# A change to a kernel

A Trainium2 kernel in raw Bass. Each change is traced through the code before it is run; then its result is given, and at the end why.

## The inputs

From the reference program:

~~~python
D_MODEL = 1024
BATCH = 1
SEQ = 512
DEPTH = 2
DEC_BATCH = 1
DEC_SEQ = 32
PAST_LEN = 1024
CHUNK = 64
Q_BLOCK = 128
N_MEM = 256
EPS = 1e-6
NEG_BIG = -1e30
EXP_CLIP = 80.0
FOX_HEADS = 8
FOX_DIM = 64
FOX_BIAS_INIT = 2.0
MLA_HEADS = 4
MLA_Q_RANK = 384
MLA_KV_RANK = 256
MLA_NOPE = 128
MLA_ROPE = 64
MLA_V = 128
ROPE_THETA = 10000.0
HG_HEADS = 4
HG_DK = 128
HG_DV = 128
X_HEADS = 4
X_DIM = 128
D_FF = 4 * D_MODEL
N_BRANCH = 3
BRANCH_W = 512
IN_SIZES = (FOX_HEADS * FOX_DIM, FOX_HEADS * FOX_DIM, FOX_HEADS * FOX_DIM, FOX_HEADS,
            MLA_Q_RANK, MLA_KV_RANK, MLA_ROPE,
            HG_HEADS * HG_DK, HG_HEADS * HG_DK, HG_HEADS * HG_DV, HG_HEADS * HG_DV,
            D_MODEL, D_MODEL, D_MODEL)
D_IN = sum(IN_SIZES)
kernel_name = 'hybrid_streaming_encoder_step'
~~~

The reference program's inputs, by name, type and shape:

~~~text
x_prompt: float32 [1, 512, 1024]
x_sample: float32 [1, 32, 1024]
cache_fox_k: float32 [2, 1, 1024, 8, 64]
cache_fox_v: float32 [2, 1, 1024, 8, 64]
cache_fox_logf: float32 [2, 1, 1024, 8]
cache_mla_ckv: float32 [2, 1, 1024, 256]
cache_mla_kpe: float32 [2, 1, 1024, 64]
state_hgrn: float32 [2, 1, 4, 128, 128]
cache_mem_k: float32 [2, 1, 256, 4, 128]
cache_mem_v: float32 [2, 1, 256, 4, 128]
mem_prompt: float32 [1, 256, 1024]
w_in: float32 [2, 1024, 7368]
b_fox: float32 [2, 8]
g_mla_q: float32 [2, 384]
w_mla_uq: float32 [2, 384, 768]
g_mla_kv: float32 [2, 256]
w_mla_ukv: float32 [2, 256, 1024]
g_hgrn_out: float32 [2, 128]
lb_hgrn: float32 [2, 512]
w_branch: float32 [2, 3, 512, 1024]
w_out: float32 [2, 1024, 1024]
w_xq: float32 [2, 1024, 512]
w_mem_k: float32 [2, 1024, 512]
w_mem_v: float32 [2, 1024, 512]
w_xo: float32 [2, 512, 1024]
w_up: float32 [2, 1024, 4096]
w_down: float32 [2, 4096, 1024]
g_norm: float32 [2, 6, 1024]
~~~

## The kernel

This version passes the check below. Parts that the changes do not touch are left out, as marked.

~~~python
from contextlib import ExitStack
import numpy as np
import concourse.bass as bass
from concourse import mybir
F32 = mybir.dt.float32
F32R = mybir.dt.float32r
U8 = mybir.dt.uint8
ALU = mybir.AluOpType
ACT = mybir.ActivationFunctionType
AX = mybir.AxisListType
P = 128
D_MODEL, SEQ, DEPTH, DEC_SEQ, PAST_LEN = 1024, 512, 2, 32, 1024
CHUNK, N_MEM, EPS, NEG_BIG, EXP_CLIP = 64, 256, 1e-6, -1e30, 80.0
FOX_HEADS, FOX_DIM = 8, 64
# ... lines 15 to 20 left out
NT = SEQ + DEC_SEQ
HALF = NT // 2
TB = SEQ // P
# ... lines 24 to 28 left out
CACHED = PAST_LEN + DEC_SEQ
RAW, SPLIT = 4, 2
MLP_GROUPS = D_FF // D_MODEL
C_FQ, C_FK, C_FV, C_FF = 0, 512, 1024, 1536
C_CQ = C_FF + FOX_HEADS
# ... lines 34 to 38 left out
K_ID, K_ONES, K_CAUSAL, K_CHUNK, K_SAMPLE, K_ROT = 0, 128, 256, 384, 512, 544
K_COS, K_SIN, K_RESET, K_SEL = 672, 672 + NT, 672 + 2 * NT, 672 + 3 * NT
K_HEAD = K_SEL + 256
K_END = K_HEAD + FOX_HEADS
V_NORM, V_CQ, V_CKV, V_HG, V_LB, V_ROWS = 0, 48, 51, 53, 54, 62
LEVELS = [64, 32, 16, 8, 4, 2, 1]
NL = len(LEVELS) + 1
LOW_ROWS = 32
BIG, SMALL = 2.0 ** 60, 2.0 ** -60
assert PAST_LEN % CHUNK == 0 and DEC_SEQ <= CHUNK
class Turns:
    def __init__(self):
        self.fills, self.uses, self.of = {}, {}, {}
    def add(self, bank, name, parts=1):
        assert name not in self.of, name
        fills, uses = self.fills.get(bank, 0), self.uses.get(bank, 0)
        self.fills[bank], self.uses[bank] = fills + parts, uses + 1
        self.of[name] = (bank, fills, uses, parts)
def weight_slots():
    s = []
    def w_in(col, n, name):
        s.extend(("w_in", 0, KT, col + P * i, P, [(name, i)]) for i in range(n))
    def branch(b):
        for j in range(KT // 2):
# ... lines 63 to 69 stand in the diff
    branch(1)
    w_in(C_HF, 4, "hf"), w_in(C_HG, 4, "hg"), w_in(C_HQ, 4, "hq"), w_in(C_HI, 4, "hi")
    branch(2)
    s.extend(("w_out", 0, KT, P * n, P, [("out", n)]) for n in range(KT))
    s.extend(("w_mem_k", 0, KT, P * n, P, [("memk", n)]) for n in range(4))
    s.extend(("w_mem_v", 0, KT, P * n, P, [("memv", n)]) for n in range(4))
    s.extend(("w_xq", 0, KT, P * n, P, [("xq", n)]) for n in range(4))
    s.extend(("w_xo", 0, 4, 256 * j, 256, [("xo", 2 * j), ("xo", 2 * j + 1)]) for j in range(4))
    for g in range(1):
        s.extend(("w_up", 0, KT, P * n, P, [("up", n)]) for n in range(KT))
        s.extend(("w_down", 0, KT, P * n, P, [("down", n)]) for n in range(KT))
    return s
SLOTS = weight_slots()
SLOT_OF = {name: n for n, s in enumerate(SLOTS) for name in s[5]}
MLP0 = SLOT_OF["up", 0]
MLP_N = 2 * KT
HG_STEP_U, HG_STEP_O = 0, 2
PREPARED = {
    "fox": {8 + 6 * j: ("foxs", 0, "KT", j) for j in range(4)},
    "mla": dict(zip((2, 4, 6, 8, 10, 12, 14, 16, 17), [("mlas", "ckvT", j) for j in range(4)] +
                    [("mlas", "kpeT", j) for j in range(2)] + [("mlas", "wukT", j) for j in range(2)] +
                    [("mlas", "qabs")])),
    "x": {4: ("xs", "KT", 0), 8: ("xs", "KT", 1)},
}
def prompt_units(heads, causal):
    return [(qb, h) for qb in range(TB) for h in range(heads)]
def plan_layer():
    t = Turns()
    count = {"g": 0, "t": 0}
    def gemm(*names):
        for n in names:
            t.add(f"G{count['g'] % 2}", n)
            count["g"] += 1
# ... lines 103 to 107 left out
    def tokens(kind):
        for tb in range(TB + 1):
            tr((kind, "tok", tb))
    def attention(kind, heads):
        n = TB * heads
        for i in range(n + 2):
            if i < n:
                t.add(f"A{i % 2}", (kind, "S", i))
            if 1 <= i <= n:
                gemm((kind, "PT", i - 1))
            if i >= 2 and (i - 2) % heads == 0:
                t.add("O", (kind, "O", (i - 2) // heads), heads)
            if i in PREPARED[kind]:
                t.add("T", PREPARED[kind][i])
    def sample(kind, banks=("A0", "A1", "T"), batches=3):
        for b in banks:
            t.add(b, (kind, "S", b))
        for j in range(batches):
            tr((kind, "PT", j))
        t.add("A0", (kind, "PV"))
    def to_features(kind):
        for f in range(4):
            tr((kind, "feat", f))
    def branch(b):
        for j in range(KT // 2):
# ... lines 133 to 144 stand in the diff
            t.add(b, (("foxs", g), "S", b))
        if g == 0:
            gemm(*[("foxs", 1, "KT", j) for j in range(4)])
        for j in range(3):
            tr((("foxs", g), "PT", j))
        t.add("A0", (("foxs", g), "PV"))
    to_features("fox")
    branch(0)
    gemm(*[("cq", n) for n in range(QT)])
    gemm(*[("ckv", n) for n in range(MT)], ("kpe", 0))
    stat(1), stat(2)
    t.add("A0", ("rot", 0, 0)), t.add("A1", ("rot", 0, 1))
    gemm(*[("qn", h) for h in range(4)], ("qpe", 0), ("qpe", 1))
    for j in (1, 2):
        t.add("A0", ("rot", j, 0)), t.add("A1", ("rot", j, 1))
    tokens("ckv")
    for h in range(4):
        gemm(("kn", h))
    for tb in range(TB):
        gemm(("vm", tb))
    attention("mla", MLA_HEADS)
    sample("mlas")
    t.add("A1", ("mlas", "o"))
    to_features("mla")
    branch(1)
    gemm(*[(k, n) for k in ("hf", "hg", "hq", "hi") for n in range(4)])
    tokens("hi")
# ... lines 172 to 220 left out
def hybrid_encoder(nc, A, O):
    with ExitStack() as ctx:
# ... lines 223 to 236 left out
        h_hi, h_lo = sb("h_hi", [P, KT, NT], F32R), sb("h_lo", [P, KT, NT], F32R)
# ... lines 238 to 253 left out
        M = alternatives(
            4 * RW,
            [("U", [P, KT, NT], F32)],
            [("fk_s", [DEC_SEQ, 512], F32), ("fo_tok", [P, TB, 512], F32), ("ncums", [FOX_HEADS, CACHED], F32),
             ("ncum_parts", [P, SEQ], F32R)])
        m_area = sb("m_area", [P, RW])
        R = alternatives(
# ... lines 261 to 264 left out
            [("fvT", [P, 4, NT], F32)],
# ... lines 266 to 270 left out
            [("hgap0", [P, 2176], F32), ("ho_tok", [P, TB, 512], F32), ("hsq", [P, HG_DIM], F32),
             ("hST", [P, TB, P], F32), ("hS0", [P, HG_HEADS, P], F32),
             ("hSf", [P, HG_HEADS, P], F32), ("hAT", [P, 2, TB, P], F32),
             ("hATs", [DEC_SEQ, 2, DEC_SEQ], F32), ("hkd", [P, NT], F32), ("hkdT", [P, TB, P], F32), ("hkdTs", [DEC_SEQ, P], F32),
# ... lines 275 to 279 left out
        S = alternatives(
            None,
            [("x_tok", [P, TB, D_MODEL], F32), ("xs_tok", [DEC_SEQ, D_MODEL], F32)],
            [("fq", [P, FOX_HEADS, NT], F32), ("fk", [P, 4, NT], F32), ("fv_tok", [P, TB, 512], F32),
             ("fv_s", [DEC_SEQ, 512], F32), ("fk_tok", [P, TB, 512], F32),
             ("foS", [P, 4, DEC_SEQ], F32), ("fq_new", [P, FOX_HEADS, DEC_SEQ], F32),
             ("flogT", [FOX_HEADS, NT], F32), ("flogf", [P, TB + 1, FOX_HEADS], F32), ("clogf", [P, CB, FOX_HEADS], F32)],
            [("ckv", [P, MT, NT], F32), ("wukv", [P, MT, 1024], F32),
             ("qn", [P, 4, NT], F32), ("qpe", [P, 2, NT], F32), ("kn", [P, 4, SEQ], F32),
             ("vm", [P, TB, 512], F32), ("ckv_s", [DEC_SEQ, 512], F32), ("moS", [P, 4, DEC_SEQ], F32),
# ... lines 290 to 297 left out
            [("hq", [P, 4, NT], F32), ("hf", [P, 4, NT], F32), ("hk", [P, 4, NT], F32), ("hg", [P, 4, NT], F32),
             ("hv", [P, TB, 512], F32), ("hv_s", [DEC_SEQ, 512], F32), ("ho_s", [DEC_SEQ, 512], F32),
             ("hE", [P, 2, NT], F32)],
            [("xq", [P, 4, NT], F32), ("mkT", [P, 4, N_MEM], F32), ("mvT", [P, 4, N_MEM], F32),
             ("mk_tok", [P, MB, 512], F32), ("mv_tok", [P, MB, 512], F32), ("xo_tok", [P, TB, 512], F32),
             ("xoS", [P, 4, DEC_SEQ], F32), ("xsK", [P, MB, 512], F32), ("xsV", [P, MB, 512], F32),
# ... lines 304 to 313 left out
        SCORES = psum[:, 4:7, :].rearrange("p a b -> p (a b)")
# ... lines 315 to 333 left out
        DMA = {n: sem("dma_" + n) for n in (
            "vecs", "state", "foxc", "wuq", "wukv", "mlac", "mem", "xsc", "clogf",
            "k_out", "v_out", "ckv_out", "mem_out", "out", "y_out")}
# ... lines 337 to 343 left out
        def filled(eng, name, part=None, t=plan, plus=0):
            bank, fills, _, parts = t.of[name]
            eng.wait_ge(FILLED[bank], fills + (parts if part is None else part) + plus)
        def emptied(eng, name, t=plan, plus=0):
            bank, _, uses, _ = t.of[name]
            eng.wait_ge(EMPTIED[bank], uses + 1 + plus)
# ... lines 350 to 360 left out
        def empty_sem(name, t=plan):
            return EMPTIED[t.of[name][0]]
        def both(tile):
            return tile.rearrange("p (a n) -> p a n", a=2)
        def g_tile(name, rows=P):
            return bank_of(name)[0:rows, :, 0:HALF]
# ... lines 367 to 380 left out
        SCALE = {"fox": 1.0, "mla": (MLA_NOPE + MLA_ROPE) ** -0.5, "x": X_DIM ** -0.5}
        SCALE[("foxs", 0)] = SCALE[("foxs", 1)] = 1.0
        SCALE["mlas"], SCALE["xs"] = SCALE["mla"], SCALE["x"]
        O_TOK = {"fox": M["fo_tok"], "mla": S["mo_tok"], "x": S["xo_tok"], "hg": R["ho_tok"]}
        O_S = {"fox": S["foS"], "mla": S["moS"], "x": S["xoS"]}
        r_hi, r_lo, U = R["r_hi"], R["r_lo"], M["U"]
# ... lines 387 to 391 left out
        def source(l, matrix, row, kt, col, cols):
            if matrix.startswith("w_branch"):
                w = A["w_branch"][bass.ds(l, 1), int(matrix[-1])]
            else:
                w = A["w_in" if matrix == "kpe" else matrix][bass.ds(l, 1)]
            w = w.rearrange("a r c -> (a r) c")
            return w[row if not isinstance(row, int) else slice(row, row + P * kt), col:col + cols] \
# ... lines 399 to 457 left out
        def level_view(tile, lv):
            w = 2 * LEVELS[lv]
            return tile[:, 0:SEQ if w > DEC_SEQ else NT].rearrange("p (b w) -> p b w", w=w)
# ... lines 461 to 484 left out
        def gemm(pe, name, hi, lo, cols=(0, NT), plus_s=0, plus_t=0, wait_h=None, kts=None, wait_r=None):
            s = SLOT_OF[name]
            _, _, kt, _, ccols, results = SLOTS[s]
            c = P * results.index(name)
            G = bank_free(pe, name, plus=plus_t)
            if c == 0:
                pe.wait_ge(weights_split, s + 1 + plus_s)
            whi = w_hi[:, s % SPLIT, :].rearrange("p (k c) -> p k c", k=kt)[:, :, c:c + P]
            wlo = w_lo[:, s % SPLIT, :].rearrange("p (k c) -> p k c", k=kt)[:, :, c:c + P]
            n = cols[1] - cols[0]
            parts = [(0, HALF), (HALF, NT)] if n == NT else [cols]
            order = [(k, a) for a in range(len(parts)) for k in range(kt)]
            if wait_h is not None or wait_r is not None:
                order = [(k, a) for k in range(kt) for a in range(len(parts))]
            for k, a in order:
                c0, c1 = parts[a]
                if a == 0 and wait_h is not None:
                    pe.wait_ge(h_lo_ready, wait_h + k + 1)
                if a == 0 and wait_r is not None:
                    pe.wait_ge(r_lo_ready, wait_r + (k + 1))
                dst = G[:, a, 0:c1 - c0]
                pe.matmul(dst, whi[:, k, :], hi[:, k, c0:c1], start=k == 0, stop=False)
                pe.matmul(dst, whi[:, k, :], lo[:, k, c0:c1], start=False, stop=False)
                last = pe.matmul(dst, wlo[:, k, :], hi[:, k, c0:c1], start=False, stop=k == kt - 1)
            last.then_inc(fill_sem(name), 1)
# ... lines 510 to 521 left out
        def tokens(pe, kind, tiles):
            for tb in range(TB + 1):
                c0, c1 = (P * tb, P * tb + P) if tb < TB else (SEQ, NT)
                bank = bank_free(pe, (kind, "tok", tb))
                at = 0
                for tile in tiles:
                    rows = tile.shape[0]
                    last = pe.transpose(bank[0:c1 - c0, at:at + rows], tile[:, c0:c1], ident[0:rows, 0:rows])
                    at += rows
                last.then_inc(fill_sem((kind, "tok", tb)), 1)
# ... lines 532 to 537 left out
                    scores(pe, qb, h, dst).then_inc(fill_sem((kind, "S", i)), 1)
# ... lines 539 to 561 left out
                bank = bank_free(pe, (kind, "PT", j))
                for tile, at in blocks:
                    cols = tile.shape[1]
                    last = pe.transpose(bank[0:cols, at:at + P], tile, ident)
                last.then_inc(fill_sem((kind, "PT", j)), 1)
            emptied(pe, (kind, "PT", (n_keys - 1) // 512))
        def to_features(pe, kind):
            emptied(pe, (kind, "O", TB - 1))
            for f in range(4):
                transposes(pe, (kind, "feat", f),
                           [(O_TOK[kind][:, tb, P * f:P * f + P], P * tb) for tb in range(TB)])
        def branch(pe, b):
            for n in range(0, KT, 2):
                gemm(pe, ("gate", b, n), h_hi, h_lo)
                gemm(pe, ("gate", b, n + 1), h_hi, h_lo)
                if n == 0 and b < 2:
                    emptied(pe, (("fox", "mla")[b], "feat", 3))
                elif n == 0:
                    pe.wait_ge(r_lo_ready, 4)
                gemm(pe, ("br", b, n), r_hi, r_lo)
                gemm(pe, ("br", b, n + 1), r_hi, r_lo)
        def fox_cached_v(g):
            return R["fVc"] if g == 0 else S["fk_tok"][:, :, :].rearrange("p a (b c) -> p (a b) c", b=2)
        def chunks(name_banks):
# ... lines 586 to 602 stand in the diff
                name = ("flogf", tb)
                pe.matmul(bank_free(pe, name)[0:c1 - c0, 0:FOX_HEADS], S["flogT"][:, c0:c1],
                          ident[0:FOX_HEADS, 0:FOX_HEADS], start=True, stop=True).then_inc(fill_sem(name), 1)
            pe.wait_ge(DMA["clogf"], 16)
            for j in range(2):
                name = ("clogf", j)
                bank = bank_free(pe, name)
                for b in range(4):
# ... lines 611 to 616 stand in the diff
                n = dst.shape[1]
                pe.matmul(dst, head_rows[:, h:h + 1].to_broadcast([P, P]), M["ncum_parts"][:, 0:n],
                          start=True, stop=True)
                return pe.matmul(dst, fq[:, h, P * qb:P * qb + P], fk[:, h // 2, 0:n],
                                 start=False, stop=True, skip_group_check=True)
            def cached_keys(name):
                _, g, _, j = name
                f, half = j // 2, j % 2
                if j == 0:
                    pe.wait_ge(DMA["foxc"], 48 + 16 * g)
                transposes(pe, name, [(R["fKc"][:, 4 * half + b, P * f:P * f + P], P * b) for b in range(4)])
            attention(pe, "fox", scores, lambda b, h: S["fv_tok"][:, b, 64 * h:64 * h + 64], FOX_DIM, cached_keys)
            for g in range(2):
                kind = ("foxs", g)
                for j in (2, 3):
                    emptied(pe, ("foxs", g, "KT", j))
                for bank, c0, c1 in chunks(("A0", "A1", "T")):
                    dst = bank_free(pe, (kind, "S", bank))
                    pe.matmul(dst[:, 0:c1 - c0], SEL[:, P * g:P * g + P], M["ncums"][:, c0:c1],
                              start=True, stop=True)
                    for f in range(2):
                        k = R["fKT"][:, f, c0:c1] if c0 < PAST_LEN else fk[:, 2 * g + f, SEQ:NT]
                        q = S["fq_new"][:, :, :].rearrange("p h n -> p (h n)")
                        q = q[:, 64 * (2 * g + f):64 * (2 * g + f) + 64]
                        last = pe.matmul(dst[64 * f:64 * f + 64, 0:c1 - c0], q, k,
                                         start=False, stop=True, skip_group_check=True)
                    last.then_inc(fill_sem((kind, "S", bank)), 1)
# ... lines 644 to 649 left out
                for f in range(2):
# ... lines 651 to 655 left out
                    last = pe.matmul(out, S["fv_s"][:, c:c + P], PTs[0:DEC_SEQ, CB, 64 * f:64 * f + 64],
# ... lines 657 to 665 left out
        def pe_mla(pe):
            ckv, kpe, wukv, qn, qpe = S["ckv"], R["kpe"], S["wukv"], S["qn"], S["qpe"]
            cq, kn, vm = S["cq"], S["kn"], S["vm"]
            for n in range(QT):
                gemm(pe, ("cq", n), h_hi, h_lo)
            for n in range(MT):
                gemm(pe, ("ckv", n), h_hi, h_lo)
            gemm(pe, ("kpe", 0), h_hi, h_lo)
# ... lines 674 to 679 left out
            for n in range(6):
                name = ("qn", n) if n < 4 else ("qpe", n - 4)
                G = bank_free(pe, name)
# ... lines 683 to 694 left out
            tokens(pe, "ckv", [ckv[:, 0, :], ckv[:, 1, :], kpe[0:MLA_ROPE, :]])
            pe.wait_ge(DMA["wukv"], 16)
            for h in range(4):
                G = bank_free(pe, ("kn", h))
# ... lines 699 to 702 left out
            for tb in range(TB):
                G = bank_free(pe, ("vm", tb))
# ... lines 705 to 750 left out
            for c in range(MT):
# ... lines 752 to 754 left out
                last = pe.matmul(dst[:, P * c:P * c + P], S["ckv_s"][:, P * c:P * c + P],
                                 S["msPT"][0:DEC_SEQ, CB, :], start=False, stop=True)
# ... lines 757 to 766 left out
        def pe_hgrn(pe):
            hq, lc, hk = S["hq"], S["hf"], S["hk"]
            for kind in ("hf", "hg", "hq", "hi"):
                for n in range(4):
                    gemm(pe, (kind, n), h_hi, h_lo)
            emptied(pe, ("hi", 3)), emptied(pe, ("hi", 2))
            tokens(pe, "hi", [R["hviT"][:, n, :] for n in range(4)])
            emptied(pe, ("hi", "tok", TB)), emptied(pe, ("hi", "tok", TB - 1))
            def products(h, lv):
                name = ("hgA", h, lv)
                G = bank_free(pe, name)
# ... lines 778 to 787 left out
                if diagonal or LEVELS[lv] < DEC_SEQ:
                    last = pe.matmul(G[0:DEC_SEQ, 1, 0:DEC_SEQ], k[:, SEQ:NT], q[:, SEQ:NT], start=True, stop=True)
# ... lines 790 to 800 left out
            def outputs(h):
# ... lines 802 to 815 left out
                pe.matmul(dst[0:DEC_SEQ, 0:P], R["hATs"][:, h % 2, :], S["hv_s"][:, P * h:P * h + P],
                          start=True, stop=False)
                pe.matmul(dst[0:DEC_SEQ, 0:P], R["hqd"][:, SEQ:NT], R["hS0"][:, h, :], start=False, stop=True) \
# ... lines 819 to 838 left out
        def pe_layer(pe):
# ... lines 840 to 851 left out
            for n in range(KT):
                if n % (KT // 2) == 0:
                    memory_transposes(4 * n // KT), memory_transposes(4 * n // KT + 1)
                gemm(pe, ("out", n), h_hi, h_lo, wait_h=KT if n == 0 else None)
# ... lines 856 to 863 left out
            gemm(pe, ("xq", 0), h_hi, h_lo, wait_h=2 * KT)
# ... lines 865 to 868 left out
            for n in range(1, 4):
                gemm(pe, ("xq", n), h_hi, h_lo)
# ... lines 871 to 901 left out
            with pe.Fori(0, MLP_GROUPS) as g:
                for n in range(KT):
                    gemm(pe, ("up", n), h_hi, h_lo, plus_s=g * MLP_N, plus_t=g * (MLP_N // 2),
# ... lines 905 to 909 left out
        def act_code():
            n = [0]
            def chain(ins):
                ins.then_inc(scalar_chain, 1)
                n[0] += 1
# ... lines 915 to 919 left out
            def rs_of(act, k, features):
                for a in range(2):
                    name = ("stat", k, a)
                    filled(act, name)
                    nc.scalar.activation(acc[:, a * HALF:(a + 1) * HALF], bank_of(name)[:, 0:HALF], ACT.Ln,
                                         bias=eps[:, 0:1], scale=1.0 / features).then_inc(empty_sem(name), 1)
                emptied(act, ("stat", k, 1)), emptied(act, ("stat", k, 0))
                exp(rs, acc, scale=-0.5).then_inc(rs_ready, 1)
            def h_high(act, base, tiles=range(KT)):
                for t in tiles:
                    act.wait_ge(h32_ready, base + t + 1)
                    copy(h_hi[:, t, :], sq[:, t, :]).then_inc(h_hi_ready, 1)
            def evacuate(act, name, out):
                filled(act, name)
                copy(out, g_tile(name, out.shape[0])).then_inc(empty_sem(name), 1)
            def square_and_keep(act, name, sq_tile, keep):
                filled(act, name)
                nc.scalar.activation(both(sq_tile), g_tile(name), ACT.Square).then_inc(square_ready, 1)
                copy(both(keep), g_tile(name)).then_inc(empty_sem(name), 1)
# ... lines 939 to 954 left out
            def attention(act, kind):
                units = prompt_units(HEADS[kind], kind != "x")
                for i in range(len(units) + 3):
                    if i < len(units):
# ... lines 959 to 962 left out
                        exp(eg[:, i % 2, 0:nk], bank_of((kind, "S", i))[:, 0:nk], bias=negmax[:, i:i + 1],
                            scale=SCALE[kind], accum_out=rsum[:, i:i + 1]).then_inc(empty_sem((kind, "S", i)), 1)
# ... lines 965 to 975 left out
            def sample(act, kind, n_keys, o_out, prepared=()):
                Ps, PTs = SBUF_P[kind]
                act.wait_ge(row_max, RMAX[kind] + 1)
                for j, c0 in enumerate(range(0, n_keys, 512)):
                    c1 = min(c0 + 512, n_keys)
                    name = (kind, "S", ("A0", "A1", "T")[j])
                    exp(Ps[:, c0:c1], SCORES[:, c0:c1], bias=negmax[:, 63:64], scale=SCALE[kind],
# ... lines 983 to 985 left out
                for j, c0 in enumerate(range(0, n_keys, 512)):
# ... lines 987 to 992 left out
                    else:
                        copy(PTs[0:DEC_SEQ, 4 * j, :], bank_of(name)[0:DEC_SEQ, 0:P]).then_inc(empty_sem(name), 1)
                name = (kind, "PV")
                filled(act, name)
                if kind[0] == "foxs":
                    pv = bank_of(name)[:, 0:P].rearrange("p (f j n) -> p f j n", f=2, j=2)
                    chain(copy(o_out[0:64], pv[0:64, :, 0, :]))
# ... lines 1000 to 1009 left out
                    copy(r_hi[:, f, 0:SEQ], bank_of(name)).then_inc(o_hi_ready, 1)
            def gates(act, b):
                for m in range(KT):
                    filled(act, ("gate", b, m))
                    if m >= 2:
                        emptied(act, ("br", b, m - 2))
                    exp(both(eg[:, m % 2, :]), g_tile(("gate", b, m)), scale=-1.0) \
                        .then_inc(empty_sem(("gate", b, m)), 1)
            def store(act, name, l, prompt, sample, key="out"):
                if prompt is not None:
                    dst = O["p_" + name][bass.ds(l, 1), 0]
                    dst = dst.rearrange("a s h d -> (a s) (h d)") if len(dst.shape) == 4 else \
                        dst.rearrange("a s c -> (a s) c")
                    act.dma_start(dst.rearrange("(b p) c -> p b c", p=P), prompt).then_inc(DMA[key], 16)
                if sample is not None:
                    dst = O["s_" + name][bass.ds(l, 1), 0]
                    dst = dst.rearrange("a s h d -> (a s) (h d)") if len(dst.shape) == 4 else \
                        dst.rearrange("a s c -> (a s) c")
                    act.dma_start(dst, sample).then_inc(DMA[key], 16)
            def act_lb(act):
                act.wait_ge(hz_vector, 1)
                exp(small[:, 8:16], small[:, 0:8]).then_inc(hz_scalar, 1)
            def cached(name, l, c0, c1):
                src = layer_of(name, l)[:, 0]
                src = src.rearrange("a s h d -> (a s) (h d)") if len(src.shape) == 4 else \
# ... lines 1035 to 1051 stand in the diff
                nc.scalar.activation(both(S["flogT"][:, :]), g_tile(name, FOX_HEADS), ACT.Identity,
                                     bias=bfox[:, 0:1]).then_inc(empty_sem(name), 1)
                act.wait_ge(ff_vector, 1)
                chain(exp(eg[0:FOX_HEADS, 0, :], eg[0:FOX_HEADS, 0, :], scale=-1.0))
# ... lines 1056 to 1061 stand in the diff
                store(act, "fox_v", l, S["fv_tok"][:, :, :], S["fv_s"][:, :], "v_out")
                load(act, R["fKc"][:, :, :], cached("cache_fox_k", l, 0, 256), "foxc")
# ... lines 1064 to 1071 stand in the diff
                    sample(act, ("foxs", g), CACHED, S["foS"][:, 2 * g:2 * g + 2, :],
                           [("foxs", 1, "KT", j) for j in range(4)] if g == 0 else [])
                emptied(act, (("foxs", 1), "PV"))
                o_high(act, "fox")
                emptied(act, ("fox", "feat", 3))
                act.wait_ge(DMA["v_out"], 64)
                for k in range(QT):
                    uq = layer_of("w_mla_uq", l).rearrange("a r (h c) -> (a r) h c", h=4)[P * k:P * k + P]
                    load(act, S["wuqn"][:, k, :, :], uq[:, :, 0:MLA_NOPE], "wuq")
                    load(act, S["wuqp"][:, k, :, :], uq[:, :, MLA_NOPE:], "wuq")
                load(act, S["wukv"][:, :, :], layer_of("w_mla_ukv", l).rearrange("a r c -> (a r) c")
                     .rearrange("(k p) c -> p k c", p=P), "wukv")
                gates(act, 0)
            def act_mla(act, l):
                for m in range(QT):
                    square_and_keep(act, ("cq", m), S["msq"][:, m, :], S["cq"][:, m, :])
                act.wait_ge(square_sum_ready, 2)
                for m in range(MT):
                    square_and_keep(act, ("ckv", m), S["msq"][:, m, :], S["ckv"][:, m, :])
                emptied(act, ("br", 0, KT - 1))
                emptied(act, ("br", 0, KT - 2))
                evacuate(act, ("kpe", 0), both(R["kpe"][:, :]))
                load(act, R["ckvc"][:, :, :], cached("cache_mla_ckv", l, 0, 256), "mlac")
                kp = R["kpec"][:, :, :].rearrange("p b (t c) -> p b t c", t=2)
# ... lines 1096 to 1099 left out
                for m in range(6):
                    name = ("qn", m) if m < 4 else ("qpe", m - 4)
                    evacuate(act, name, both(S["qn"][:, m, :] if m < 4 else S["qpe"][:, m - 4, :]))
# ... lines 1103 to 1108 left out
                store(act, "mla_ckv", l, o[:, :, 0:256], S["ckv_s"][:, 0:256], "ckv_out")
                store(act, "mla_kpe", l, o[:, :, 256:320], S["ckv_s"][:, 256:320], "ckv_out")
# ... lines 1111 to 1119 left out
            def act_hgrn(act, l):
# ... lines 1121 to 1123 left out
                for m in range(4):
                    evacuate(act, ("hf", m), both(hf[:, m, :]))
                def other(kind, m):
                    if kind == "hq":
                        evacuate(act, ("hq", m), both(S["hq"][:, m, :]))
                    elif kind == "hi":
                        if m == 0:
                            emptied(act, ("br", 1, KT - 1)), emptied(act, ("br", 1, KT - 2))
                        evacuate(act, ("hi", m), both(R["hviT"][:, m, :]))
                    else:
                        filled(act, ("hg", m))
                        exp(both(S["hg"][:, m, :]), g_tile(("hg", m)), scale=-1.0).then_inc(empty_sem(("hg", m)), 1)
                others = [(kind, m) for kind in ("hg", "hq", "hi") for m in range(4)]
                ta, tb_, tc, td, te = eg[:, 0, :], eg[:, 1, :], acc, rs, hE[:, 0, :]
                for h in range(HG_HEADS):
                    act.wait_ge(hz_vector, 2 + 3 * h)
                    chain(exp(ta, ta, scale=-1.0))
                    wait_chain(act)
                    chain(nc.scalar.activation(tb_, ta, ACT.Ln, bias=1.0))
# ... lines 1143 to 1145 left out
                    chain(nc.scalar.activation(tc, tc, ACT.Ln))
                    chain(nc.scalar.activation(td, td, ACT.Ln))
                    exp(hk[:, h, :], te, scale=-1.0).then_inc(hz_scalar, 1)
# ... lines 1149 to 1152 left out
                def keep_kd(h):
# ... lines 1154 to 1159 left out
                    copy(R["hkdTs"][:, :], bank_of(name)[0:DEC_SEQ, 0:P]).then_inc(empty_sem(name), 1)
                def keep_outputs(h):
                    prompt, new = ("hg", "O", h), ("hg", "Os", h)
                    filled(act, prompt), filled(act, new)
                    blocks = [(bank_of(prompt)[:, P * tb:P * tb + P], P) for tb in range(TB)] + \
                        [(bank_of(new)[0:DEC_SEQ, 0:P], DEC_SEQ)]
                    for tb, (o, rows) in enumerate(blocks):
                        chain(nc.scalar.activation(R["hsq"][0:rows, :], o, ACT.Square,
                                                   accum_out=small[0:rows, tb:tb + 1]))
                        wait_chain(act)
                    for rows, c0, c1 in ((P, 0, TB), (DEC_SEQ, TB, TB + 1)):
                        rms = small[0:rows, c0:c1]
                        chain(nc.scalar.activation(rms, rms, ACT.Ln, bias=eps[0:rows, 0:1], scale=1.0 / HG_DIM))
                    wait_chain(act)
                    for rows, c0, c1 in ((P, 0, TB), (DEC_SEQ, TB, TB + 1)):
                        chain(exp(small[0:rows, c0:c1], small[0:rows, c0:c1], scale=-0.5))
                    wait_chain(act)
                    for tb, (o, rows) in enumerate(blocks):
                        out = R["ho_tok"][:, tb, P * h:P * h + P] if tb < TB else S["ho_s"][:, P * h:P * h + P]
                        ins = nc.scalar.activation(out, o, ACT.Copy, scale=small[0:rows, tb:tb + 1])
                        if tb < TB - 1:
                            chain(ins)
                        else:
                            ins.then_inc(empty_sem(prompt if tb < TB else new), 1)
                for h in range(HG_HEADS):
                    for lv, half in enumerate(LEVELS):
                        i = h * len(LEVELS) + lv
                        n_tok = SEQ if 2 * half > DEC_SEQ else NT
                        e = hE[:, i % 2, 0:n_tok].rearrange("p (b w) -> p b w", w=2 * half)
                        act.wait_ge(hl_diff, i + 1)
                        chain(exp(e[:, :, half:], e[:, :, half:]))
                        exp(e[:, :, 0:half], e[:, :, 0:half], scale=-1.0).then_inc(hl_exp, 1)
# ... lines 1192 to 1195 left out
                        if lv == 5:
                            act.wait_ge(hd_diff, h + 1)
                            chain(exp(R["hqd"][:, :], hf[:, h, :]))
                            chain(exp(R["hkd"][:, :], R["hkd"][:, :], scale=-1.0))
                            lcp = hf[:, h, 0:SEQ].rearrange("p (b w) -> p b w", w=P)
                            chain(exp(small[:, 16:16 + TB], lcp[:, :, P - 1]))
# ... lines 1202 to 1218 left out
            def act_cross(act, l):
                filled(act, ("gate", 2, KT - 1)), filled(act, ("br", 2, KT - 1))
                for m in range(KT):
                    emptied(act, ("br", 2, m))
                    copy(h_hi[:, m, :], U[:, m, :]).then_inc(h_hi_ready, 1)
# ... lines 1224 to 1248 left out
                for kind, tile in (("mem_k", S["mk_tok"]), ("mem_v", S["mv_tok"])):
                    emptied(act, (kind.replace("_", ""), "tok", 1)), emptied(act, (kind.replace("_", ""), "tok", 0))
                    store(act, kind, l, tile[:, :, :], None, "mem_out")
                for m in range(4):
                    evacuate(act, ("xq", m), both(S["xq"][:, m, :]))
# ... lines 1254 to 1269 left out
            def act_mlp(act):
                with act.Fori(0, MLP_GROUPS) as g:
                    plus = g * (MLP_N // 2)
                    for m in range(KT):
# ... lines 1274 to 1279 left out
                        nc.scalar.activation(both(S["t1"][:, m % 2, :]), g_tile(name), ACT.Relu) \
# ... lines 1281 to 1304 left out
        def dve_code():
            n = [0]
            V = nc.vector
            def step(v, ins):
                n[0] += 1
                ins.then_inc(vector_chain, 1)
                v.wait_ge(vector_chain, n[0])
            def square_sum(v, k, tiles):
                base = SQ0[k]
                for t in range(1, NORMS[k]):
                    v.wait_ge(square_ready, base + t + 1)
                    first = tiles[:, 0, :] if t == 1 else acc
                    ins = V.tensor_tensor(acc, first, tiles[:, t, :], ALU.add)
                    if t < NORMS[k] - 1:
                        step(v, ins)
                    else:
                        ins.then_inc(square_sum_ready, 1)
            def low(v, t, base, src):
                v.wait_ge(h_hi_ready, base + t + 1)
                V.tensor_tensor(h_lo[:, t, :], src[:, t, :], h_hi[:, t, :].bitcast(F32), ALU.subtract) \
# ... lines 1325 to 1335 left out
            def to_tokens(v, kind, prompt, sample, cols):
                for tb in range(TB + 1):
                    name = (kind, "tok", tb)
                    filled(v, name)
                    dst = prompt[:, tb, 0:cols] if tb < TB else sample[:, 0:cols]
                    V.tensor_copy(dst, bank_of(name)[0:dst.shape[0], 0:cols]).then_inc(empty_sem(name), 1)
            def attention(v, kind, mask, dv):
# ... lines 1343 to 1353 left out
                for i, (qb, h) in enumerate(units):
# ... lines 1355 to 1360 left out
                    ins = V.tensor_reduce(negmax[:, i:i + 1], bank[:, 0:nk], AX.X, ALU.max, negate=True)
                    if SCALE[kind] != 1.0:
                        step(v, ins)
                        ins = V.tensor_scalar_mul(negmax[:, i:i + 1], negmax[:, i:i + 1], SCALE[kind])
                    ins.then_inc(row_max, 1)
# ... lines 1366 to 1368 left out
            def sample(v, kind, n_keys, masked):
# ... lines 1370 to 1372 left out
                if masked:
                    new = SCORES[:, PAST_LEN:CACHED]
                    step(v, V.tensor_tensor(new, new, cst[:, K_SAMPLE:K_SAMPLE + DEC_SEQ], ALU.add))
                ins = V.tensor_reduce(negmax[:, 63:64], SCORES[:, 0:n_keys], AX.X, ALU.max, negate=True)
                if SCALE[kind] != 1.0:
                    step(v, ins)
                    ins = V.tensor_scalar_mul(negmax[:, 63:64], negmax[:, 63:64], SCALE[kind])
                ins.then_inc(row_max, 1)
# ... lines 1381 to 1395 left out
            def merge(v, b):
                for m in range(KT):
# ... lines 1398 to 1402 left out
                    filled(v, name)
                    if b == 0:
                        V.tensor_tensor(both(U[:, m, :]), g_tile(name), both(e), ALU.mult).then_inc(empty_sem(name), 1)
                    else:
                        step(v, V.tensor_tensor(both(e), g_tile(name), both(e), ALU.mult))
                        V.tensor_tensor(U[:, m, :], U[:, m, :], e, ALU.add).then_inc(empty_sem(name), 1)
            def vectors(v):
                name = ("vec",)
                filled(v, name)
                V.tensor_copy(gT[:, 0:V_ROWS], bank_of(name)[:, 0:V_ROWS]).then_inc(empty_sem(name), 1)
                emptied(v, name)
            def lower_bound(v):
                l0, l1 = gT[:, V_LB:V_LB + 4], gT[:, V_LB + 4:V_LB + 8]
                step(v, V.tensor_tensor(small[:, 16:20], l0, l1, ALU.max))
                step(v, V.tensor_tensor(small[:, 0:4], l0, small[:, 16:20], ALU.subtract))
                V.tensor_tensor(small[:, 4:8], l1, small[:, 16:20], ALU.subtract).then_inc(hz_vector, 1)
                v.wait_ge(hz_scalar, 1)
                step(v, V.tensor_tensor(small[:, 16:20], small[:, 8:12], small[:, 12:16], ALU.add))
                step(v, V.reciprocal(small[:, 20:24], small[:, 16:20]))
                step(v, V.tensor_tensor(small[:, 8:12], small[:, 8:12], small[:, 20:24], ALU.mult))
                step(v, V.tensor_tensor(small[:, 12:16], small[:, 12:16], small[:, 20:24], ALU.mult))
                step(v, V.tensor_scalar(small[:, 16:20], small[:, 8:12], lbsel[:, 0:1], None, ALU.mult))
                step(v, V.scalar_tensor_tensor(small[:, 24:28], small[:, 12:16], lbsel[:, 1:2], small[:, 16:20],
                                               ALU.mult, ALU.add))
# ... lines 1427 to 1442 stand in the diff
                    filled(v, name)
                    V.tensor_copy(S["flogf"][0:rows, tb, :], bank_of(name)[0:rows, 0:FOX_HEADS]) \
                        .then_inc(empty_sem(name), 1)
                v.wait_ge(ff_vector, 2)
                step(v, V.memset(e0, 1.0))
                parts, ncums = M["ncum_parts"], M["ncums"]
                step(v, V.tensor_tensor_scan(e1[:, 0:SEQ], e0[:, 0:SEQ], flog[:, 0:SEQ], 0.0, ALU.mult, ALU.subtract))
                high = parts[0:FOX_HEADS, :]
# ... lines 1451 to 1458 stand in the diff
                    init = 0.0 if j == 0 else ncums[:, 511:512]
                    V.tensor_tensor_scan(ncums[:, 512 * j:512 * j + 512], e0[:, 0:512], bank_of(name)[0:FOX_HEADS, :],
                                         init, ALU.mult, ALU.subtract).then_inc(empty_sem(name), 1)
# ... lines 1462 to 1467 stand in the diff
                o_low(v, "fox")
                merge(v, 0)
            def rope(v, j, tile):
                t = eg[:, 0, :]
                for a in range(2):
                    name = ("rot", j, a)
                    c = slice(a * HALF, (a + 1) * HALF)
                    filled(v, name)
                    V.tensor_tensor(t[:, c], bank_of(name)[:, 0:HALF], SIN[:, c], ALU.mult).then_inc(empty_sem(name), 1)
                    emptied(v, name)
                step(v, V.tensor_tensor(tile, tile, COS, ALU.mult))
                V.tensor_tensor(tile, tile, t, ALU.add).then_inc(rope_ready, 1)
                v.wait_ge(rope_ready, j + 1)
            def dve_mla(v):
                cq, ckv = S["cq"], S["ckv"]
                for k, nt, tile, col in ((1, QT, cq, V_CQ), (2, MT, ckv, V_CKV)):
                    square_sum(v, k, S["msq"])
                    v.wait_ge(rs_ready, k + 1)
                    for t in range(nt):
                        ins = V.scalar_tensor_tensor(tile[:, t, :], tile[:, t, :], gT[:, col + t:col + t + 1], rs,
                                                     ALU.mult, ALU.mult)
                        if k == 1 and t == nt - 1:
                            ins.then_inc(cqn_ready, 1)
                        else:
                            step(v, ins)
# ... lines 1493 to 1495 left out
                to_tokens(v, "ckv", S["mo_tok"], S["ckv_s"], 320)
# ... lines 1497 to 1501 left out
            def dve_hgrn(v):
# ... lines 1503 to 1530 left out
                def scale(i):
# ... lines 1532 to 1541 left out
                def choose(h, lv):
# ... lines 1543 to 1546 left out
                    G = bank_of(name)
                    mask = masks[:, lv, :].unsqueeze(1).to_broadcast([P, TB, P])
                    ins = V.copy_predicated(AT[:, h % 2, :, :], mask, G[:, 0, :].rearrange("p (b t) -> p b t", b=TB))
                    if lv == NL - 1 or LEVELS[lv] < DEC_SEQ:
                        ins = V.copy_predicated(ATs[:, h % 2, :], masks[0:DEC_SEQ, lv, 0:DEC_SEQ],
                                                G[0:DEC_SEQ, 1, 0:DEC_SEQ])
                    ins.then_inc(empty_sem(name), 1)
# ... lines 1554 to 1584 left out
                to_tokens(v, "hi", S["hv"], S["hv_s"], 512)
                v.wait_ge(zeros_ready, 4)
                for i, (h, lv) in enumerate(items):
                    scale(i)
# ... lines 1589 to 1607 left out
                for f in range(4):
# ... lines 1609 to 1618 left out
                    V.scalar_tensor_tensor(e[:, SEQ:NT], bank_of(name)[:, 0:DEC_SEQ], g, hg[:, f, SEQ:NT],
# ... lines 1620 to 1660 left out
            def dve_mlp(v):
                for t in range(KT):
                    step(v, V.memset(U[:, t, :], 0.0))
                with v.Fori(0, MLP_GROUPS) as g:
# ... lines 1665 to 1675 left out
                    for m in range(KT):
                        name = ("down", m)
                        filled(v, name, plus=plus)
                        V.tensor_tensor(both(U[:, m, :]), both(U[:, m, :]), g_tile(name), ALU.add) \
# ... lines 1680 to 1772 left out
_INS = ["x_prompt", "x_sample", "cache_fox_k", "cache_fox_v", "cache_fox_logf", "cache_mla_ckv", "cache_mla_kpe",
        "state_hgrn", "cache_mem_k", "cache_mem_v", "mem_prompt", "w_in", "b_fox", "g_mla_q", "w_mla_uq",
        "g_mla_kv", "w_mla_ukv", "g_hgrn_out", "lb_hgrn", "w_branch", "w_out", "w_xq", "w_mem_k", "w_mem_v",
        "w_xo", "w_up", "w_down", "g_norm"]
_OUTS = {
    "y_prompt": (1, SEQ, D_MODEL), "y_sample": (1, DEC_SEQ, D_MODEL),
    "p_fox_k": (DEPTH, 1, SEQ, FOX_HEADS, FOX_DIM), "p_fox_v": (DEPTH, 1, SEQ, FOX_HEADS, FOX_DIM),
# ... lines 1780 to 1782 left out
    "s_fox_k": (DEPTH, 1, DEC_SEQ, FOX_HEADS, FOX_DIM), "s_fox_v": (DEPTH, 1, DEC_SEQ, FOX_HEADS, FOX_DIM),
    "s_fox_logf": (DEPTH, 1, DEC_SEQ, FOX_HEADS), "s_mla_ckv": (DEPTH, 1, DEC_SEQ, MLA_KV_RANK),
    "s_mla_kpe": (DEPTH, 1, DEC_SEQ, MLA_ROPE), "s_hgrn_state": (DEPTH, 1, HG_HEADS, HG_DIM, HG_DIM),
}
def shape_constants():
# ... lines 1788 to 1793 left out
    j = np.arange(DEC_SEQ)
    c[:, K_SAMPLE:K_SAMPLE + DEC_SEQ] = np.where((i % DEC_SEQ)[:, None] >= j[None, :], 0.0, NEG_BIG)
# ... lines 1796 to 1802 left out
    pos = np.concatenate([np.arange(SEQ), PAST_LEN + np.arange(DEC_SEQ)]).astype(np.float32)
# ... lines 1804 to 1838 left out
~~~

## The check

Each version is built for the chip and then run in the instruction-level simulator with its race detector on. The run must end, and the outputs must be finite and agree with the reference within bounds. A version can fail by a data race, a semaphore race, a deadlock, NaN or inf, wrong values, a read of memory that it has not written, or a refusal by the build. The simulator fills memory that was never written with NaN and refuses most reads of bytes that still belong to an earlier tile.

## Change 1, to the kernel above

~~~diff
--- before.py
+++ after.py
@@ -63,7 +63,7 @@
             for n in (2 * j, 2 * j + 1):
                 s.append(("w_in", 0, KT, C_GATE + D_MODEL * b + P * n, P, [("gate", b, n)]))
             s.append((f"w_branch{b}", 0, 4, 256 * j, 256, [("br", b, 2 * j), ("br", b, 2 * j + 1)]))
-    w_in(C_FQ, 4, "fq"), w_in(C_FK, 4, "fk"), w_in(C_FV, 4, "fv"), w_in(C_FF, 1, "ff")
+    w_in(C_FF, 1, "ff"), w_in(C_FQ, 4, "fq"), w_in(C_FK, 4, "fk"), w_in(C_FV, 4, "fv")
     branch(0)
     w_in(C_CQ, QT, "cq"), w_in(C_CKV, MT, "ckv")
     s.append(("kpe", 0, KT, C_KPE, MLA_ROPE, [("kpe", 0)]))
@@ -133,12 +133,14 @@
             gemm(("gate", b, 2 * j), ("gate", b, 2 * j + 1), ("br", b, 2 * j), ("br", b, 2 * j + 1))
     tr(("vec",))
     stat(0)
-    gemm(*[("fq", n) for n in range(4)], *[("fk", n) for n in range(4)], *[("fv", n) for n in range(4)])
-    gemm(("ff", 0))
-    tokens("fk"), tokens("fv")
+    gemm(("ff", 0), *[("fq", n) for n in range(4)])
     for tb in range(TB + 1):
         tr(("flogf", tb))
     tr(("clogf", 0)), tr(("clogf", 1))
+    gemm(*[("fk", n) for n in range(4)], ("fv", 0))
+    tokens("fk")
+    gemm(*[("fv", n) for n in range(1, 4)])
+    tokens("fv")
     attention("fox", FOX_HEADS)
     for g in range(2):
         for b in ("A0", "A1", "T"):
@@ -586,17 +588,9 @@
             return list(zip(name_banks, (0, 512, 1024), (512, 1024, CACHED)))
         def pe_fox(pe):
             fq, fk = S["fq"], S["fk"]
+            gemm(pe, ("ff", 0), h_hi, h_lo, wait_h=0)
             for n in range(4):
-                gemm(pe, ("fq", n), h_hi, h_lo, wait_h=0 if n == 0 else None)
-            for n in range(4):
-                gemm(pe, ("fk", n), h_hi, h_lo)
-            for n in range(4):
-                gemm(pe, ("fv", n), h_hi, h_lo)
-            gemm(pe, ("ff", 0), h_hi, h_lo)
-            emptied(pe, ("fk", 3))
-            tokens(pe, "fk", [fk[:, n, :] for n in range(4)])
-            emptied(pe, ("fv", 3))
-            tokens(pe, "fv", [R["fvT"][:, n, :] for n in range(4)])
+                gemm(pe, ("fq", n), h_hi, h_lo)
             pe.wait_ge(ff_vector, 2)
             for tb in range(TB + 1):
                 c0, c1 = (P * tb, P * tb + P) if tb < TB else (SEQ, NT)
@@ -611,6 +605,15 @@
                     last = pe.matmul(bank[0:FOX_HEADS, P * b:P * b + P], S["clogf"][:, 4 * j + b, :], ident,
                                      start=True, stop=True)
                 last.then_inc(fill_sem(name), 1)
+            for n in range(4):
+                gemm(pe, ("fk", n), h_hi, h_lo)
+            gemm(pe, ("fv", 0), h_hi, h_lo)
+            emptied(pe, ("fk", 3))
+            tokens(pe, "fk", [fk[:, n, :] for n in range(4)])
+            for n in range(1, 4):
+                gemm(pe, ("fv", n), h_hi, h_lo)
+            emptied(pe, ("fv", 3))
+            tokens(pe, "fv", [R["fvT"][:, n, :] for n in range(4)])
             pe.wait_ge(ncum_ready, 1)
             emptied(pe, ("fv", "tok", TB))
             def scores(pe, qb, h, dst):
@@ -1035,17 +1038,6 @@
                     src.rearrange("a s c -> (a s) c")
                 return src[:, c0:c1].rearrange("(b p) c -> p b c", p=P)
             def act_fox(act, l):
-                for m in range(4):
-                    filled(act, ("fq", m))
-                    for j in range(2):
-                        r = slice(64 * j, 64 * j + 64)
-                        ins = nc.scalar.activation(both(S["fq"][r, 2 * m + j, :]), g_tile(("fq", m))[r], ACT.Copy,
-                                                   scale=FOX_DIM ** -0.5)
-                        ins.then_inc(empty_sem(("fq", m)), 1) if j else chain(ins)
-                for m in range(4):
-                    evacuate(act, ("fk", m), both(S["fk"][:, m, :]))
-                for m in range(4):
-                    evacuate(act, ("fv", m), both(R["fvT"][:, m, :]))
                 name = ("ff", 0)
                 filled(act, name)
                 act.wait_ge(DMA["vecs"], VECS)
@@ -1056,6 +1048,19 @@
                 wait_chain(act)
                 nc.scalar.activation(eg[0:FOX_HEADS, 1, :], eg[0:FOX_HEADS, 0, :], ACT.Ln, bias=1.0) \
                     .then_inc(ff_scalar, 1)
+                for m in range(4):
+                    filled(act, ("fq", m))
+                    for j in range(2):
+                        r = slice(64 * j, 64 * j + 64)
+                        ins = nc.scalar.activation(both(S["fq"][r, 2 * m + j, :]), g_tile(("fq", m))[r], ACT.Copy,
+                                                   scale=FOX_DIM ** -0.5)
+                        ins.then_inc(empty_sem(("fq", m)), 1) if j else chain(ins)
+                emptied(act, ("flogf", TB)), emptied(act, ("flogf", TB - 1))
+                store(act, "fox_logf", l, S["flogf"][:, 0:TB, :], S["flogf"][0:DEC_SEQ, TB, :], "v_out")
+                for m in range(4):
+                    evacuate(act, ("fk", m), both(S["fk"][:, m, :]))
+                for m in range(4):
+                    evacuate(act, ("fv", m), both(R["fvT"][:, m, :]))
                 emptied(act, ("fk", "tok", TB)), emptied(act, ("fk", "tok", TB - 1))
                 store(act, "fox_k", l, S["fk_tok"][:, :, :], M["fk_s"][:, :], "k_out")
                 emptied(act, ("fv", "tok", TB)), emptied(act, ("fv", "tok", TB - 1))
@@ -1064,8 +1069,6 @@
                 load(act, R["fVc"][:, :, :], cached("cache_fox_v", l, 0, 256), "foxc")
                 act.wait_ge(DMA["k_out"], 32)
                 load(act, fox_cached_v(1), cached("cache_fox_v", l, 256, 512), "foxc")
-                emptied(act, ("flogf", TB)), emptied(act, ("flogf", TB - 1))
-                store(act, "fox_logf", l, S["flogf"][:, 0:TB, :], S["flogf"][0:DEC_SEQ, TB, :], "v_out")
                 attention(act, "fox")
                 load(act, R["fKc"][:, :, :], cached("cache_fox_k", l, 256, 512), "foxc")
                 for g in range(2):
@@ -1427,16 +1430,11 @@
                 step(v, V.tensor_scalar(small[:, 28:32], small[:, 24:28], -1.0, 1.0, ALU.mult, ALU.add))
             def dve_fox(v):
                 e0, e1, flog = eg[0:FOX_HEADS, 0, :], eg[0:FOX_HEADS, 1, :], S["flogT"][:, :]
-                for j in range(2):
-                    r = slice(64 - 64 * j, 128 - 64 * j)
-                    step(v, V.memset(S["fq"][r, :, :].rearrange("p (m t) n -> p m t n", t=2)[:, :, j, :], 0.0))
                 step(v, V.memset(M["ncum_parts"][:, :].bitcast(F32), 0.0))
                 emptied(v, ("ff", 0))
                 V.scalar_tensor_tensor(e0, flog, -1.0, flog, ALU.mult, ALU.max).then_inc(ff_vector, 1)
                 v.wait_ge(ff_scalar, 1)
                 V.scalar_tensor_tensor(flog, flog, 0.0, e1, ALU.min, ALU.subtract).then_inc(ff_vector, 1)
-                to_tokens(v, "fk", S["fk_tok"], M["fk_s"], 512)
-                to_tokens(v, "fv", S["fv_tok"], S["fv_s"], 512)
                 for tb in range(TB + 1):
                     rows = P if tb < TB else DEC_SEQ
                     name = ("flogf", tb)
@@ -1451,8 +1449,6 @@
                 step(v, V.tensor_copy(high, e1[:, 0:SEQ]))
                 step(v, V.tensor_tensor(parts[LOW_ROWS:LOW_ROWS + FOX_HEADS, :], e1[:, 0:SEQ], high.bitcast(F32),
                                         ALU.subtract))
-                emptied(v, ("fq", 3)), emptied(v, ("fq", 2))
-                step(v, V.tensor_copy(S["fq_new"][:, :, :], S["fq"][:, :, SEQ:NT]))
                 for j in range(2):
                     name = ("clogf", j)
                     filled(v, name)
@@ -1462,6 +1458,13 @@
                     emptied(v, name)
                 V.tensor_tensor_scan(ncums[:, PAST_LEN:CACHED], e0[:, 0:DEC_SEQ], flog[:, SEQ:NT],
                                      ncums[:, PAST_LEN - 1:PAST_LEN], ALU.mult, ALU.subtract).then_inc(ncum_ready, 1)
+                emptied(v, ("fq", 3)), emptied(v, ("fq", 2))
+                step(v, V.tensor_copy(S["fq_new"][:, :, :], S["fq"][:, :, SEQ:NT]))
+                for j in range(2):
+                    r = slice(64 - 64 * j, 128 - 64 * j)
+                    step(v, V.memset(S["fq"][r, :, :].rearrange("p (m t) n -> p m t n", t=2)[:, :, j, :], 0.0))
+                to_tokens(v, "fk", S["fk_tok"], M["fk_s"], 512)
+                to_tokens(v, "fv", S["fv_tok"], S["fv_s"], 512)
                 attention(v, "fox", cst[:, K_CAUSAL:K_CAUSAL + P], FOX_DIM)
                 for g in range(2):
                     sample(v, ("foxs", g), CACHED, True)
~~~

### Trace

**Step 1. Hunks in order.**
- `weight_slots`: the `ff` slot moves ahead of `fq`, `fk`, `fv`.
- `plan_layer`: G order becomes ff, fq0-3, fk0-3, fv0, fv1-3. The flogf and clogf turns of the transpose banks now precede the fk and fv tokens.
- `pe_fox`, two hunks: ff first with `wait_h=0`, then fq, flogf, clogf, fk, fv0, fk tokens, fv1-3, fv tokens.
- `act_fox`, three hunks: ff evacuation and exp/Ln first, then fq, the logf store, fk, fv. The old late logf store goes.
- `dve_fox`, three hunks: the zero memset of `S["fq"]` moves from the head to after the last scan and after the copy into `S["fq_new"]`. The fk and fv token copies move behind it.

**Step 2. Weight slots.** `gemm` finds `s = SLOT_OF[name]` and waits `weights_split >= s + 1`. New slots are ff=0, fq=1..4, fk=5..8, fv=9..12. PE consumes them in that order. The branch slots still start at 13. The ff slot was already P columns wide through `w_in`, so its width is unchanged. This closes.

**Step 3. G turns.** Plan indices: ff 0 (G0), fq0 1 (G1), fq3 4 (G0), fk0 5 (G1), fk2 7 (G1), fk3 8 (G0), fv0 9 (G1), fv2 11 (G1), fv3 12 (G0). PE and ACT both follow that order. The total is 13, as before, so later parities hold.

**Step 4. Does PE know that fk is evacuated before its tokens?** `emptied(pe, ("fk", 3))` covers G0. fv0 on G1 has a `bank_free`, whose body is left out, but it is the bank wait before reuse, so it covers fk2. Nothing is missing for fk.

**Step 5. Same question for fv.** `emptied(pe, ("fv", 3))` covers G0 only. Formerly ff, on G0 after fv2, brought the wait on fv2. Now fv2 sits on G1 and no printed PE wait on G1 follows before the tokens. Does PE read `fvT[:, 2, :]` unordered? ACT evacuates fv2 before fv3 in one queue, and the Trainium skill's PSUM page calls the ScalarE queue strict FIFO. That page states queue order, and no completion order of two ACTIVATEs is spelled out. The fq evacuation shows what ordering this kernel already uses: the j=0 half goes to `chain`, only j=1 increments `empty_sem`, and DVE read both halves after `emptied`. So a later ACT increment already covered an earlier ACT write on the passing path. This remains a lesser risk, not a finding.

**Step 6. Can the new order lock up?** PE issues ff and fq, then waits `ff_vector >= 2`. ACT evacuates ff; DVE does `emptied(v, ("ff", 0))` and its first increment; ACT exps and takes Ln, giving `ff_scalar`; DVE makes the second. None of this needs fk or fv. PE's fq2 needs G1 freed by ACT on fq0, which follows Ln; Ln needs only DVE. PE then fills flogf 0..4, DVE empties each, and ACT's wait on flogf TB opens. clogf needs its DMA, PE and DVE only. fk follows. No cycle appears in the printed lines.

**Step 7. The stores.** Four increments of 16 on `v_out` total 64 before and after: logf prompt and sample, and fv prompt and sample. The only printed wait is `DMA["v_out"], 64`, after all four. `k_out` still reaches 32. `flogf` is written by DVE, and ACT waits on both of the last two banks before the store.

**Step 8. The fq memset against prompt scores.** DVE zeroes rows 64..127 of even heads (j=0) and rows 0..63 of odd heads (j=1). ACT writes rows 0..63 of even heads and 64..127 of odd heads. The regions are disjoint. PE scores wait on `ncum_ready` and on `emptied(pe, ("fv", "tok", TB))`. The latter is incremented by DVE after the stepped memsets, so scores see zeros even though `ncum_ready` now fires earlier.

**Step 9. Who writes the bytes that fq_new copies?** The new order is:

`step(v, V.tensor_copy(S["fq_new"][:, :, :], S["fq"][:, :, SEQ:NT]))`

and only afterwards the two `V.memset(S["fq"][r, ...], 0.0)`. The copy takes all 128 rows, all eight heads and columns 512..543. `emptied` on fq3 and fq2 assures only ACT's half of the rows per head. The complementary halves held zeros formerly, because the memset led `dve_fox`. No other printed line zeroes them, and nothing later writes `fq_new` in the printed code.

**Step 10. What lies there in the first layer?** `S` is a set of alternatives over one space. Taking each list laid out from its start, `x_tok` is 4 × 1024 = 4096 words on all rows, and `xs_tok` is words 4096..5119 on rows 0..31 only. `fq` is 8 × 544 = 4352 words. Head 0 columns 512..543 are words 512..543, stale `x_tok` in rows 64..127. Head 4 starts at 2176, so its words 2688..2719 are stale too. Head 7 starts at 3808, so its columns are words 4320..4351. Its unwritten half is rows 0..63. Rows 0..31 hold `xs_tok`; rows 32..63 have no printed writer before the copy. They hold the NaN fill, unless the left-out prologue or another layout puts something there.

**Step 11. Does it reach a result?** The sample scores multiply `q` from `fq_new`, full 128 rows by 64 columns, with `fKT` or `fk[:, 2 * g + f, SEQ:NT]`, full 128 rows holding both heads of a pair. The zeros were what removed the other head. For g=1, f=1 the q slice is columns 192..255, heads 6 and 7. Rows 32..63 of head 7 bring NaN into every score of that head. Max, exp and PV carry it on to the sample output. For the other heads the cross term is stale x times keys: finite but wrong. Zeroing `fq` later does not touch the copy already made.

**Step 12. Remaining places.** The scans use `e0`, `e1`, `flog` as before, and `e0` is set to 1.0 after `ff_vector` 2. The fk tokens then fill the transpose banks after clogf, in the same order in plan, PE and DVE.

**Step 13. Weighing.** The certain fault is the copy of `fq` before its zero halves exist. It happens in the first layer on every schedule. Its first symptom should be NaN from the never-filled rows of head 7. A report as an unwritten read is the close alternative, and wrong values would remain if the left-out layout has finite bytes there. The fv2 ordering is a weaker race candidate. The forecast is failure by NaN.

Verdict before the run: it produces NaN or inf (chance of passing: 4 in 100).

### Result

The version read memory that it had not written, or went out of bounds.

~~~text
RuntimeError: Attempt to read data for sbuf tensor fq (id: 70) accessed memory that's potentially conflicting with
  - x_tok (line 236, 
~~~

## Trying a fix

Step 9 found this fault. The message's `fq` (id 70) is the source of the `fq_new` copy; the unzeroed half still belongs to `x_tok`, whose line 236 ends the cut text. A repair can zero both halves before that copy; swapping them keeps the reordering.

~~~diff
--- before.py
+++ after.py
@@ -1459,9 +1459,9 @@
                 V.tensor_tensor_scan(ncums[:, PAST_LEN:CACHED], e0[:, 0:DEC_SEQ], flog[:, SEQ:NT],
                                      ncums[:, PAST_LEN - 1:PAST_LEN], ALU.mult, ALU.subtract).then_inc(ncum_ready, 1)
-                emptied(v, ("fq", 3)), emptied(v, ("fq", 2))
-                step(v, V.tensor_copy(S["fq_new"][:, :, :], S["fq"][:, :, SEQ:NT]))
                 for j in range(2):
                     r = slice(64 - 64 * j, 128 - 64 * j)
                     step(v, V.memset(S["fq"][r, :, :].rearrange("p (m t) n -> p m t n", t=2)[:, :, j, :], 0.0))
+                emptied(v, ("fq", 3)), emptied(v, ("fq", 2))
+                step(v, V.tensor_copy(S["fq_new"][:, :, :], S["fq"][:, :, SEQ:NT]))
                 to_tokens(v, "fk", S["fk_tok"], M["fk_s"], 512)
                 to_tokens(v, "fv", S["fv_tok"], S["fv_s"], 512)
~~~

Both stepped memsets finish before the copy, and the bank waits still cover the halves that ACT writes, so every copied element is written. The memsets and ACT touch disjoint rows, and no count or space changes. The main remaining risk is a hidden ordering fault: `fv` 2 has no own wait before its tokens, and the first `fq` halves rely on ACT completion order. A left-out load of `clogf` is a smaller risk. Chance of passing: 80 in 100.

The patched version passed the check.

The run confirms that zeroing before the copy cures the fault. The passing run is the simulator's; the patched version was not run on a chip. The patch gives up only the place of the copy ahead of the memsets: `ff` still leads and the memsets still follow the last scan. The order of `fv` 2 before its tokens raised no report, but `emptied(pe, ("fv", 3))` still names G0 alone. In the try's "the bank waits still cover the halves that ACT writes", only the j=1 half of each `fq` result increments `empty_sem`, and the j=0 half rests on the order in which ACT completes its writes. No other printed place needs the same mend.

## Why change 1 failed

The check refuses most reads of bytes that still belong to an earlier tile. In a space of alternatives, a tile's bytes are its own only once written, and an `emptied` wait vouches only for ACT's halves. The memsets at the head of `dve_fox` protected the copy before.

A chip would be harmed too: stale values in `fq_new` would add the other head's keys to the sample scores.

The trace in hindsight. The trace found the right fault but forecast the wrong symptom: the run ended in a refused read, with no NaN reported. Step 9 decided it.

Step 13 is false in "Its first symptom should be NaN from the never-filled rows of head 7". The copy also covers `x_tok` bytes, which step 10 itself placed under head 0, and the simulator refuses such a read before any score exists. Step 11 likewise follows scores that the simulated run never reached.

Step 10 assumed that each list starts at the same place; the message confirms only that `fq` and `x_tok` overlap.

Step 5 is unsound in "So a later ACT increment already covered an earlier ACT write on the passing path". Before the change, ACT reached `wait_chain(act)` after the chained `fq` halves, and DVE waited on `ff_scalar` before its copy. That wait likely covered those halves, though its body is left out. Change 1 puts the chained `fq` halves after that wait, so they rest on a later ACT increment, as `fv` 2 does, in the patched version, which passed the race detector. Steps 4 and 5 also leaned on the left-out body of `bank_free`.

To carry over. When a write that alone fills some bytes of a tile, such as a zeroing memset, or a read of those bytes is moved, check that the write still comes before every read of them, including copies taken from the tile. In a space shared by alternatives, expect such a read to hit the earlier tile's bytes.
